# A change to a kernel

A Trainium2 kernel in raw Bass for eight cores. Each change is traced through the code before it is run; then its result is given, and at the end why.

## The reference

~~~python
import jax, jax.numpy as jnp
from jax import lax
import numpy as np
D_MODEL = 1024
BATCH = 8
SEQ = 8192
DEPTH = 1
DEC_BATCH = 16
DEC_SEQ = 32
PAST_LEN = 2048
CHUNK = 64
SGU_CHUNK = 128
N_SGU_HEADS = 4
SGU_WIDTH = D_MODEL // 2
SGU_HEAD_DIM = SGU_WIDTH // N_SGU_HEADS
N_CONV_GROUPS = 4
CONV_WIDTH = D_MODEL // 2
CONV_K = 3
MIX_WIDTH = SGU_WIDTH + CONV_WIDTH
IN_PROJ = 2 * SGU_WIDTH + 3 * CONV_WIDTH
N_MEM = 256
N_MEM_HEADS = 4
MEM_HEAD_DIM = D_MODEL // N_MEM_HEADS
D_FF = -(-8 * D_MODEL // (3 * 256)) * 256
ALPHA = (2.0 * DEPTH) ** 0.25
BETA = (8.0 * DEPTH) ** -0.25
LN_EPS = 1e-5
kernel_name = 'hybrid_sgu_shortconv_memxattn_step'
def _layernorm(x, g, b):
    xf = x.astype(jnp.float32)
    mu = jnp.mean(xf, axis=-1, keepdims=True)
    xc = xf - mu
    var = jnp.mean(jnp.square(xc), axis=-1, keepdims=True)
    return (xc * lax.rsqrt(var + LN_EPS) * g + b).astype(x.dtype)
def _chunk_mask(n):
    idx = jnp.arange(n) // CHUNK
    return idx[None, :] <= idx[:, None]
def _sgu_prompt(u, v, w_s, b_s):
    bsz, s = v.shape[0], v.shape[1]
    n = s // SGU_CHUNK
    w = jnp.where(_chunk_mask(SGU_CHUNK)[None], w_s, 0.0).astype(v.dtype)
    vc = v.reshape(bsz, n, SGU_CHUNK, N_SGU_HEADS, SGU_HEAD_DIM)
    mixed = jnp.einsum('hij,bnjhc->bnihc', w, vc) + b_s.T[None, None, :, :, None]
    return u * mixed.reshape(u.shape)
def _sgu_sample(u, v, w_s, b_s):
    t = v.shape[1]
    w = jnp.where(_chunk_mask(t)[None], w_s[:, :t, :t], 0.0).astype(v.dtype)
    mixed = jnp.einsum('hij,bjhc->bihc', w, v) + b_s[:, :t].T[None, :, :, None]
    return u * mixed
def _layer(x, conv_prev, mem_k, mem_v, sgu_fn,
           w_in, sgu_ln_g, sgu_ln_b, w_s, b_s, w_conv, w_out, ln_mix_g, ln_mix_b,
           w_q, w_mem_o, ln_mem_g, ln_mem_b,
           w_gate, w_up, w_down, ln_ffn_g, ln_ffn_b):
    bsz, s, _ = x.shape
    z = x @ w_in
    u, v, gb, gc, xin = jnp.split(
        z, np.cumsum([SGU_WIDTH, SGU_WIDTH, CONV_WIDTH, CONV_WIDTH]).tolist(), axis=-1)
    u = u.reshape(bsz, s, N_SGU_HEADS, SGU_HEAD_DIM)
    v = _layernorm(v.reshape(bsz, s, N_SGU_HEADS, SGU_HEAD_DIM), sgu_ln_g, sgu_ln_b)
    a_out = sgu_fn(u, v, w_s, b_s).reshape(bsz, s, SGU_WIDTH)
    cx = gc * xin
    cat = jnp.concatenate([conv_prev, cx], axis=1)
    conv = (cat[:, 0:s] * w_conv[0] + cat[:, 1:s + 1] * w_conv[1]
            + cat[:, 2:s + 2] * w_conv[2])
    conv_state = cat[:, -(CONV_K - 1):]
    b_out = gb * conv
    mix = jnp.concatenate([a_out, b_out], axis=-1) @ w_out
    x = _layernorm(ALPHA * x + mix, ln_mix_g, ln_mix_b)
    q = (x @ w_q).reshape(bsz, s, N_MEM_HEADS, MEM_HEAD_DIM)
    sc = jnp.einsum('bshd,bmhd->bhsm', q, mem_k).astype(jnp.float32) * (MEM_HEAD_DIM ** -0.5)
    p = jax.nn.softmax(sc, axis=-1).astype(x.dtype)
    o = jnp.einsum('bhsm,bmhd->bshd', p, mem_v).reshape(bsz, s, D_MODEL)
    x = _layernorm(ALPHA * x + o @ w_mem_o, ln_mem_g, ln_mem_b)
    f = (jax.nn.silu(x @ w_gate) * (x @ w_up)) @ w_down
    x = _layernorm(ALPHA * x + f, ln_ffn_g, ln_ffn_b)
    return x, conv_state, v
def setup_inputs(seed: int = 0) -> dict:
    key = jax.random.key(seed)
    ks = iter(jax.random.split(key, 40))
    nrm = lambda shape, scale: jax.random.normal(next(ks), shape, jnp.float32) * scale
    gain = lambda shape: 1.0 + nrm(shape, 0.01)
    L = DEPTH
    return {
        'x_prompt': nrm((BATCH, SEQ, D_MODEL), 1.0),
        'x_sample': nrm((DEC_BATCH, DEC_SEQ, D_MODEL), 1.0),
        'cache_mem_k': nrm((L, DEC_BATCH, N_MEM, N_MEM_HEADS, MEM_HEAD_DIM), 1.0),
        'cache_mem_v': nrm((L, DEC_BATCH, N_MEM, N_MEM_HEADS, MEM_HEAD_DIM), BETA),
        'state_conv': nrm((L, DEC_BATCH, CONV_K - 1, CONV_WIDTH), 1.0),
        'mem_prompt': nrm((BATCH, N_MEM, D_MODEL), 1.0),
        'w_in': nrm((L, D_MODEL, IN_PROJ), D_MODEL ** -0.5),
        'sgu_ln_g': gain((L, N_SGU_HEADS, SGU_HEAD_DIM)),
        'sgu_ln_b': nrm((L, N_SGU_HEADS, SGU_HEAD_DIM), 0.01),
        'w_s': nrm((L, N_SGU_HEADS, SGU_CHUNK, SGU_CHUNK), SGU_CHUNK ** -0.5),
        'b_s': gain((L, N_SGU_HEADS, SGU_CHUNK)),
        'w_conv': nrm((L, CONV_K, CONV_WIDTH), CONV_K ** -0.5),
        'w_out': nrm((L, MIX_WIDTH, D_MODEL), BETA * MIX_WIDTH ** -0.5),
        'ln_mix_g': gain((L, D_MODEL)),
        'ln_mix_b': nrm((L, D_MODEL), 0.01),
        'w_q': nrm((L, D_MODEL, D_MODEL), D_MODEL ** -0.5),
        'w_mem_k': nrm((L, D_MODEL, D_MODEL), D_MODEL ** -0.5),
        'w_mem_v': nrm((L, D_MODEL, D_MODEL), BETA * D_MODEL ** -0.5),
        'w_mem_o': nrm((L, D_MODEL, D_MODEL), BETA * D_MODEL ** -0.5),
        'ln_mem_g': gain((L, D_MODEL)),
        'ln_mem_b': nrm((L, D_MODEL), 0.01),
        'w_gate': nrm((L, D_MODEL, D_FF), D_MODEL ** -0.5),
        'w_up': nrm((L, D_MODEL, D_FF), D_MODEL ** -0.5),
        'w_down': nrm((L, D_FF, D_MODEL), BETA * D_FF ** -0.5),
        'ln_ffn_g': gain((L, D_MODEL)),
        'ln_ffn_b': nrm((L, D_MODEL), 0.01),
    }
def reference(x_prompt, x_sample, cache_mem_k, cache_mem_v, state_conv, mem_prompt,
              w_in, sgu_ln_g, sgu_ln_b, w_s, b_s, w_conv, w_out, ln_mix_g, ln_mix_b,
              w_q, w_mem_k, w_mem_v, w_mem_o, ln_mem_g, ln_mem_b,
              w_gate, w_up, w_down, ln_ffn_g, ln_ffn_b):
    hp, hs = x_prompt, x_sample
    bp = x_prompt.shape[0]
    mk_p, mv_p, cv_p, cv_s, sv_s = [], [], [], [], []
    for l in range(DEPTH):
        shared = (w_in[l], sgu_ln_g[l], sgu_ln_b[l], w_s[l], b_s[l], w_conv[l], w_out[l],
                  ln_mix_g[l], ln_mix_b[l], w_q[l], w_mem_o[l], ln_mem_g[l], ln_mem_b[l],
                  w_gate[l], w_up[l], w_down[l], ln_ffn_g[l], ln_ffn_b[l])
        mk = (mem_prompt @ w_mem_k[l]).reshape(bp, N_MEM, N_MEM_HEADS, MEM_HEAD_DIM)
        mv = (mem_prompt @ w_mem_v[l]).reshape(bp, N_MEM, N_MEM_HEADS, MEM_HEAD_DIM)
        pad = jnp.zeros((bp, CONV_K - 1, CONV_WIDTH), hp.dtype)
        hp, cp, _ = _layer(hp, pad, mk, mv, _sgu_prompt, *shared)
        hs, cs, vs = _layer(hs, state_conv[l], cache_mem_k[l], cache_mem_v[l], _sgu_sample, *shared)
        mk_p.append(mk); mv_p.append(mv); cv_p.append(cp); cv_s.append(cs); sv_s.append(vs)
    mem_k_prompt = jnp.stack(mk_p)
    mem_v_prompt = jnp.stack(mv_p)
    conv_prompt = jnp.stack(cv_p)
    conv_sample = jnp.stack(cv_s)
    sgu_v_sample = jnp.stack(sv_s)
    return (hp, hs, mem_k_prompt, mem_v_prompt, conv_prompt, conv_sample, sgu_v_sample)
~~~

## The kernel

This version passes the check below. Parts that the changes do not touch are left out, as marked.

~~~python
import contextlib
import heapq
import numpy as np
import concourse.bass as bass
import concourse.mybir as mybir
# ... lines 6 to 11 stand in the diff
DFF = 2816
NF = DFF // 128
ALPHA = 2.0 ** 0.25
EPS = 1e-5
NCORES = 8
TT = 512
T_DMA = 3
# ... lines 19 to 35 left out
        self.bank = None
# ... lines 37 to 45 left out
    def rearrange(self, *a, **k):
        return View(self.lease, self.steps + (("rearrange", a, k),))
    def bitcast(self, *a, **k):
        return View(self.lease, self.steps + (("bitcast", a, k),))
# ... lines 50 to 68 left out
        self.fn = fn
# ... lines 70 to 76 left out
        self.dur = dur
# ... lines 78 to 85 left out
        self.table = table
        self.leases = []
class Sched:
# ... lines 89 to 97 left out
    def op(self, eng, fn, reads=(), writes=(), dma=None, dur=0.1, nbytes=0, pkt=8, table=None, dprio=0.0):
        o = Op(eng, fn, dma, dur, self.prio + dprio, nbytes, pkt, len(self.ops), table)
        deps = []
        for b in reads:
            deps.extend(b.writers)
            if b.excl:
                deps.extend(r for r in b.readers if r.eng != eng)
        for b in writes:
            deps.extend(b.writers)
            deps.extend(b.readers)
        seen = set()
        for d in deps:
            if d is o or id(d) in seen:
                continue
            seen.add(id(d))
            o.deps.append(d)
        for b in reads:
            b.readers.append(o)
        for b in writes:
            if b.readers:
                b.writers = [o]
                b.readers = []
            else:
                b.writers.append(o)
        for b in {id(b): b for b in list(reads) + list(writes)}.values():
            if b.lease is not None:
                b.lease.ops.append(o)
                o.leases.append(b.lease)
        self.ops.append(o)
        return o
    def settle(self):
# ... lines 129 to 136 left out
        first = {}
# ... lines 138 to 151 left out
    def order(self):
# ... lines 153 to 158 left out
        table = None
# ... lines 160 to 226 left out
        while ev:
# ... lines 228 to 275 left out
            else:
                occ = o.dur
                if e == "scalar" and o.table is not None:
                    if table is not None and o.table != table:
                        occ += 1.4
                    table = o.table
# ... lines 282 to 294 left out
    def emit(self, final_wait_eng="sync"):
# ... lines 296 to 331 left out
        with contextlib.ExitStack() as st:
            sems = {e: st.enter_context(nc.semaphore("s_" + e)) for e in COMPUTE}
            dsems = {s: st.enter_context(nc.semaphore("d_" + s)) for s in streams}
            block = st.enter_context(nc.Block())
            for e in QUEUES:
# ... lines 337 to 339 left out
                def body(eng, ops=ops, e=e):
# ... lines 341 to 343 left out
                    for o in ops:
# ... lines 345 to 348 left out
                        for s, c in o.dmadeps.items():
# ... lines 350 to 352 left out
                        inst = o.fn(view if o.leases else eng)
# ... lines 354 to 357 left out
                    if e == final_wait_eng:
                        for s, c in total.items():
                            if dwaited.get(s, 0) < c:
                                eng.wait_ge(dsems[s], c)
                getattr(block, e)(body)
A_PIECES = ["in_v"] + ["in_c%d" % m for m in range(4)] + ["out0", "out1"]
B_PIECES = ["gu%d" % j for j in range(NF // 2)] + ["d%d_%d" % (h, k) for h in range(2) for k in range(3)]
# ... lines 365 to 370 stand in the diff
def piece_cols(name):
    return 3072 if name in ("d0_2", "d1_2") else 4096
def build(NT, debug=False):
    nc = bass.Bass("TRN2", target_bir_lowering=False)
    SEQ = NT * TT
# ... lines 376 to 379 left out
    xp = din("x_prompt", [SEQ, D])
    xpT = din("x_prompt_t", [128, NT, 8, TT])
    xs = din("x_sample", [64, D])
    xsT = din("x_sample_t", [128, 8, 64])
    kT = din("mem_k_t", [3, 128, 8, 256])
    vS_in = din("v_sample", [2, 128, 2, D])
    wp = din("w_pieces", [len(W_PIECES), 128, 4096])
# ... lines 387 to 392 left out
    ln_g = [din("ln_mix_g", [1, D]), din("ln_mem_g", [1, D]), din("ln_ffn_g", [1, D])]
    ln_b = [din("ln_mix_b", [1, D]), din("ln_mem_b", [1, D]), din("ln_ffn_b", [1, D])]
    yp = dout("y_prompt", [SEQ, D])
    ys = dout("y_sample", [64, D])
    mk_o = dout("mem_k_prompt", [256, D])
    mv_o = dout("mem_v_prompt", [256, D])
    cvp_o = dout("conv_prompt", [128, 8])
# ... lines 400 to 406 stand in the diff
        def T(name, shape, dt):
            return st.enter_context(nc.sbuf_tensor(name, shape, dt))
        banks = [st.enter_context(nc.psum_tensor("bank%d" % i, [128, 512], F32)) for i in range(8)]
        S = Sched(nc, banks, {"A": range(8), "B": range(8)})
        op = S.op
        B = {}
        def buf(name, excl=False):
            if name not in B:
                B[name] = Buf(name, excl)
            return B[name]
        NRA, NRB = 3, 4
        ring = {"A": [T("ra%d" % i, [128, 4096], BF16) for i in range(NRA)],
                "B": [T("rb%d" % i, [128, 4096], BF16) for i in range(NRB)]}
# ... lines 420 to 435 stand in the diff
        biasT = T("biasT", [128, 4, 128], F32)
# ... lines 437 to 442 stand in the diff
        halo_p = T("halo_p", [128, 4, 2], F32)
        mhalf = T("mhalf", [128, 4], F32)
        NST = 11
        stat = [T("stat%d" % i, [128, 4 if i in (8, 9) else 2, 6], F32) for i in range(NST)]
        mv = [T("mv%d" % i, [128, 4, 2], F32) for i in range(NST)]
# ... lines 448 to 460 stand in the diff
        def c_mm(n, cols):
            return n * max(0.056, (cols + 6) / 2400.0)
        def c_v(cols):
# ... lines 464 to 466 left out
        def V(fn, reads, writes, cols, **k):
            return op("vector", fn, reads, writes, dur=c_v(cols), **k)
        def A(fn, reads, writes, cols, **k):
            return op("scalar", fn, reads, writes, dur=c_a(cols), **k)
        def P(fn, reads, writes, dur, **k):
            return op("gpsimd", fn, reads, writes, dur=dur, **k)
        def MM(items, reads, writes, cols):
            items = list(items)
            def fn(e):
                for (o_, l_, r_, s_, p_) in items:
                    i_ = e.matmul(o_, lhsT=l_, rhs=r_, start=s_, stop=p_)
                return i_
            return op("tensor", fn, reads, writes, dur=c_mm(len(items), cols))
        ctr = {}
        def rot(name, n):
            i = ctr.get(name, 0)
            ctr[name] = i + 1
            return i % n
        rctr = {"A": 0, "B": 0}
        stored = set()
        pinned = set()
        def slot(r):
            n = NRA if r == "A" else NRB
            while (r, rctr[r] % n) in pinned:
                rctr[r] += 1
            i = rctr[r] % n
            rctr[r] += 1
            return i, ring[r][i], buf("ring%s%d" % (r, i))
        def store(name, src, b, stream, nco=4096):
            dst = wsc[sidx[name]]
            op("sync", lambda e: e.dma_start(out=dst[:, 0:nco], in_=src[:, 0:nco]), [b], [buf("wsc_" + name)],
               dma=stream, nbytes=256 * nco, dprio=0.05)
            stored.add(name)
# ... lines 500 to 524 stand in the diff
        op("sync", lambda e: e.dma_start(out=tmp[0][:], in_=wsT.rearrange("j h i -> j (h i)")), [], [buf("tmp0")], dma="c1", nbytes=1 << 18)
        op("sync", lambda e: e.dma_start(out=sg[0][:], in_=bsr.to_broadcast([128, 512])), [], [buf("sg0")], dma="c2", nbytes=1 << 18)
        for z in range(2):
            op("gpsimd", lambda e, z=z: e.dma_start(out=WTS[z * 32:(z + 1) * 32, :, z * 32:(z + 1) * 32], in_=wsT_s),
# ... lines 529 to 532 left out
        def load_x_rows(c, s):
            op("gpsimd", lambda e: e.dma_start(out=c.x[s], in_=xp[c.t * TT + s * 128:c.t * TT + (s + 1) * 128, :]),
               [], c.bx[s][:1], dma="xr%d_%d" % (c.t, s), nbytes=1 << 19, pkt=4)
        def flip_x(c, s):
            j = rot("xb", NXB)
            V(lambda e: e.tensor_copy(out=xb[j][:], in_=c.x[s]), c.bx[s][:1], [buf("xb%d" % j)], 1024)
            flip(xb[j][:], buf("xb%d" % j), 128, 8, c.F0[:, :, s * 128:(s + 1) * 128], buf(c.pre + "F0_%d" % s), c.pl)
        def load_x(t, after=()):
# ... lines 541 to 551 left out
        bk, bb = bank("A")
# ... lines 553 to 557 left out
        bk, bb = bank("A")
# ... lines 559 to 568 left out
        def sgu_v(bk, bb, SP, emit_out):
# ... lines 570 to 573 left out
            for h in range(4):
                V(lambda e, h=h: e.bn_aggr(out=mv[i][0:SP, h, :], in_=stat[i][0:SP, h, :]),
                  [buf("stat%d" % i)], [buf("mv%d" % i)], 6)
            rsqrt_stats(i, SP, 4)
            V(lambda e: e.scalar_tensor_tensor(out=nm[i][0:SP, :], in0=mv[i][0:SP, :, 0], scalar=-1.0, in1=rs[i][0:SP, :],
                                               op0=ALU.mult, op1=ALU.mult), [buf("mv%d" % i), buf("rs%d" % i)], [buf("nm%d" % i)], 4)
            for h in range(4):
                emit_out(i, h)
        def resid(bk, bb, xv, bx, half, SP, i):
            sl = slice(half * 512, (half + 1) * 512)
            V(lambda e: e.scalar_tensor_tensor(out=xv[:, sl], in0=xv[:, sl], scalar=ALPHA, in1=bk[0:SP, :],
                                               op0=ALU.mult, op1=ALU.add), [bb, bx[half]], [bx[half]], 512)
            V(lambda e: e.bn_stats(out=stat[i][0:SP, half, :], in_=xv[:, sl]), [bx[half]], [buf("stat%d" % i)], 512)
        def ln_apply(xv, bx, SP, li, i):
            V(lambda e: e.bn_aggr(out=mv[i][0:SP, 0, :], in_=stat[i][0:SP, 0:2, :].rearrange("p a b -> p (a b)")),
              [buf("stat%d" % i)], [buf("mv%d" % i)], 12)
            rsqrt_stats(i, SP, 1)
            V(lambda e: e.scalar_tensor_tensor(out=xv, in0=xv, scalar=mv[i][0:SP, 0, 0:1], in1=lng[li][0:SP, :],
# ... lines 592 to 614 stand in the diff
        def prompt_tile(t):
            c = Tile()
            c.sample = False
            c.t = t
            c.pre, c.F0, c.F1, c.vh, c.hold, c.pl = "", F0, F1, vh, False, "A"
            i = t % 2
            c.x = [xbuf[i][:, s, :] for s in range(4)]
            c.bx = [[buf("x%d_%d" % (i, s))] * 2 for s in range(4)]
            c.y = [yp[t * TT + s * 128:t * TT + (s + 1) * 128, :] for s in range(4)]
            return c
        def in_proj_v(c, rg, brg, parts=None):
            parts = parts or [(0, 8, brg)]
            if c.sample:
                bk, bb = bank(c.pl)
                for k0, k1, bp in parts:
                    MM([(bk[0:64, :], FS0[:, k, :], rg[:, k * 512:(k + 1) * 512], k == 0, k == 7) for k in range(k0, k1)],
# ... lines 631 to 653 left out
        def in_proj_c(c, m, rg, brg):
            w0 = 8 + 3 * m
            if c.sample:
                FT, bF, n, nseg, L = FS0, [buf("FS0")], 64, 2, 32
                bk, bb = bank(c.pl)
                MM([(bk[:, g * 64:(g + 1) * 64], rg[:, k * 512 + g * 128:k * 512 + (g + 1) * 128], FT[:, k, :], k == 0, k == 7)
                    for g in range(4) for k in range(8)], bF + [brg], [bb], 64)
                pxin, pgc, pgb, pu = [(bk[:, g * 64:(g + 1) * 64], bb) for g in range(4)]
                dst, b_dst = FS1, [buf("FS1_%d" % (4 + m)), buf("FS1_%d" % m)]
                gain, bias = None, biasS[:, m, None, :]
            else:
                FT, bF, n, nseg, L = c.F0, [buf(c.pre + "F0_%d" % s) for s in range(4)], TT, 1, TT
                dst, b_dst = c.F1, [buf(c.pre + "F1_%d" % (4 + m)), buf(c.pre + "F1_%d" % m)]
                def proj(g):
                    bk, bb = bank(c.pl)
                    MM([(bk[:], rg[:, k * 512 + g * 128:k * 512 + (g + 1) * 128], FT[:, k, :], k == 0, k == 7) for k in range(8)],
                       bF + [brg], [bb], 512)
                    return bk[:], bb
                pxin = proj(0)
# ... lines 673 to 681 stand in the diff
                  [buf("small")], [bcx], 4)
            else:
                A(lambda e: e.activation(out=cx3[:, 0, 0:2], in_=halo_p[:, m, :], func=AF.Copy), [buf("halo_p%d" % m), buf("halo_p")], [bcx], 2)
                pgc = proj(1)
            V(lambda e: e.tensor_tensor(out=cx3[:, :, 2:2 + L], in0=pgc[0].rearrange("p (g l) -> p g l", g=nseg),
                                        in1=xs_.rearrange("p (g l) -> p g l", g=nseg), op=ALU.mult), [pgc[1], bxi], [bcx], n)
            if c.sample:
                A(lambda e: e.activation(out=hal_s[:, 4 * m:4 * m + 4].rearrange("p (b r) -> p b r", b=2), in_=cx3[:, :, L:L + 2], func=AF.Copy),
                  [bcx], [buf("hal_s")], 4)
            else:
                A(lambda e: e.activation(out=halo_p[:, m, :], in_=cx3[:, 0, L:L + 2], func=AF.Copy), [bcx], [buf("halo_p%d" % m)], 2)
            A(lambda e: e.activation(out=ac3, in_=cx3[:, :, 0:L], func=AF.Copy, scale=smallT[:, w0:w0 + 1]), [bcx, buf("small")], [bac], n)
            for k in (1, 2):
                V(lambda e, k=k: e.scalar_tensor_tensor(out=ac3, in0=cx3[:, :, k:k + L], scalar=smallT[:, w0 + k:w0 + k + 1], in1=ac3,
                                                        op0=ALU.mult, op1=ALU.add), [bcx, bac, buf("small")], [bac], n)
# ... lines 697 to 708 left out
            MM([(bk[:, s * 128:(s + 1) * 128], c.vh[:, s, m * 128:(m + 1) * 128], WT[:, m, :], True, True) for s in range(4)],
               [buf(c.pre + "vh%d" % s) for s in range(4)] + [buf("WT")], [bb], 128)
            k = rot("tmp", 2)
            V(lambda e: e.scalar_tensor_tensor(out=tmp[k][:].rearrange("p (s i) -> p s i", s=4), in0=bk[:].rearrange("p (s i) -> p s i", s=4),
                                               scalar=smallT[:, m:m + 1], in1=biasT[:, m, None, :].to_broadcast([128, 4, 128]),
                                               op0=ALU.mult, op1=ALU.add), [bb, buf("small"), buf("biasT")], [buf("tmp%d" % k)], 512)
            pu = proj(3)
            V(lambda e: e.tensor_tensor(out=dst[:, m, :], in0=tmp[k][:], in1=pu[0], op=ALU.mult), [buf("tmp%d" % k), pu[1]], [b_dst[1]], 512)
        def out_half(c, half, rg, brg, li):
            if c.sample:
                if half == 0:
                    c.st = 10
                bk, bb = bank("A")
                src, b_src = ((FS1, [buf("FS1_%d" % k) for k in range(8)]), (FSq, [buf("FSq0"), buf("FSq1")]))[li]
                MM([(bk[0:64, :], src[:, k, :], rg[:, k * 512:(k + 1) * 512], k == 0, k == 7) for k in range(8)], b_src + [brg], [bb], 512)
                resid(bk, bb, xS[:], [buf("xS0"), buf("xS1")], half, 64, c.st)
# ... lines 725 to 731 stand in the diff
                MM([(bk[:], c.F1[:, k, s * 128:(s + 1) * 128], rg[:, k * 512:(k + 1) * 512], k == 0, k == 7) for k in range(8)],
                   [buf(c.pre + "F1_%d" % k) for k in range(8)] + [brg], [bb], 512)
                i = s
                bx = c.bx[s]
                resid(bk, bb, c.x[s], bx, half, 128, i)
                if half == 1:
                    ln_apply(c.x[s], bx[:1], 128, li, i)
                    if not c.hold:
# ... lines 740 to 746 stand in the diff
                    bk, bb = bank("A")
                    cc = ch % 4
                    MM([(bk[:], rg[:, k * 512 + cc * 128:k * 512 + (cc + 1) * 128], F0[:, k, :], k == 0, k == 7) for k in range(8)],
                       [buf("F0_%d" % s) for s in range(4)] + [brg], [bb], 512)
                    A(lambda e, bk=bk, ch=ch: e.activation(out=F1[:, ch, :], in_=bk[:], func=AF.Exp, scale=1.0 / 16.0),
                      [bb], [buf("F1_%d" % ch)], 512, table="exp")
                norm_p(F1, "F1_", h, TT)
        def norm_p(FT, bn, h, n):
            bk, bb = bank("A")
            MM([(bk[:, 0:n], ones_bf[:], FT[:, 2 * h + mc, :], mc == 0, mc == 1) for mc in range(2)],
               [buf("ones"), buf(bn + str(2 * h)), buf(bn + str(2 * h + 1))], [bb], n)
            A(lambda e: e.activation(out=rden[:, 0:n], in_=bk[:, 0:n], func=AF.Ln), [bb], [buf("rden")], n, table="exp")
            A(lambda e: e.activation(out=rden[:, 0:n], in_=rden[:, 0:n], func=AF.Exp, scale=-1.0), [buf("rden")], [buf("rden")], n, table="exp")
# ... lines 760 to 771 stand in the diff
                  [bb, buf("sg%d" % i)], [buf("hS")], 128)
# ... lines 773 to 789 stand in the diff
                if kp == 0:
                    if half == 0:
                        c.st = 10
                    c.dbk = bank("A")
                bk, bb = c.dbk
                MM([(bk[0:64, :], hS[:, k, :], rg[:, (k - k0) * 512:(k - k0 + 1) * 512], k == 0, k == NF - 1) for k in range(k0, k1)],
                   [buf("hS"), brg], [bb], 512)
                if kp == 2:
                    bx = [buf("xS0"), buf("xS1")]
                    resid(bk, bb, xS[:], bx, half, 64, c.st)
                    if half == 1:
                        ln_apply(xS[:], bx, 64, 2, c.st)
                        op("sync", lambda e: e.dma_start(out=ys, in_=xS[:]), bx, [], dma="o_s", nbytes=1 << 18)
                return
            if kp == 0:
                c.dbk = [bank("B") for _ in range(4)]
            for s in range(4):
                bk, bb = c.dbk[s]
                MM([(bk[:], hT[:, k, s * 128:(s + 1) * 128], rg[:, (k - k0) * 512:(k - k0 + 1) * 512], k == 0, k == NF - 1) for k in range(k0, k1)],
                   [buf("hT%d" % k) for k in range(k0, k1)] + [brg], [bb], 512)
                if kp == 2:
                    bx = c.bx[s]
                    resid(bk, bb, c.x[s], bx, half, 128, 4 + s)
# ... lines 813 to 819 stand in the diff
        FSq = hv[:, 10240:10752].rearrange("p (k n) -> p k n", k=8)
        KT, memT = [fv[:, i * 2048:(i + 1) * 2048].rearrange("p (k m) -> p k m", k=8) for i in range(2)]
        VT = vh.rearrange("p s n -> p (s n)").rearrange("p (k m) -> p k m", k=8)
        KS = [hv[:, i * 2048:(i + 1) * 2048].rearrange("p (k m) -> p k m", k=8) for i in range(2)]
        VS = [hv[:, 4096 + i * 2048:4096 + (i + 1) * 2048].rearrange("p (c d) -> p c d", c=2) for i in range(2)]
        kst = [hS.rearrange("p f n -> p (f n)")[:, i * 512:(i + 1) * 512] for i in range(2)] + [hv[:, 10752:11264]]
        mslot = {}
        def fill(name):
            r = "B" if name == "n1" else "A"
            i, dst, b = slot(r)
            pinned.add((r, i))
            mslot[name] = (dst, b, i)
            return dst, b
        def evac(dst, src, bb, b_dst, cols, i):
            if i % 2 or i == 4:
                A(lambda e: e.activation(out=dst, in_=src, func=AF.Copy), [bb], [b_dst], cols)
            else:
                V(lambda e: e.tensor_copy(out=dst, in_=src), [bb], [b_dst], cols)
        def mem_proj(pn, half, dsto, dT, b_dT, own=()):
            rg, brg = piece("B", "%s%d" % (pn, half), 0, 0.0)
            for mc in range(2):
# ... lines 841 to 847 stand in the diff
                   dma="o_kv%d" % j, nbytes=1 << 18, pkt=2)
                i = rot("kst", 3)
                A(lambda e, bk=bk, i=i: e.activation(out=kst[i], in_=bk[:], func=AF.Copy), [bb], [buf("kst%d" % i)], 512)
                flip(kst[i], buf("kst%d" % i), 128, 4, dT[:, half * 4:half * 4 + 4, mc * 128:(mc + 1) * 128], b_dT, "B", own)
        def fold_m(hp):
            rg, brg = piece("B", "qT%d" % hp, 0, 0.0)
            dst, b_dst = fill("m%d" % hp)
            for kc in range(8):
                bk, bb = bank("B")
                MM([(bk[:, i * 256:(i + 1) * 256], rg[:, (2 * i + dc) * 1024 + kc * 128:(2 * i + dc) * 1024 + (kc + 1) * 128],
                     KT[:, 4 * hp + 2 * i + dc, :], dc == 0, dc == 1) for i in range(2) for dc in range(2)],
                   [brg, buf("KT%d" % hp)], [bb], 256)
                evac(dst[:, kc * 512:(kc + 1) * 512], bk[:], bb, b_dst, 512, kc % 4 + 1)
            store("m%d" % hp, dst, b_dst, "wM%d" % hp)
        def fold_n(half, rg, brg):
            dst, b_dst = fill("n%d" % half)
# ... lines 864 to 927 left out
        def first_A(cS, c, c1):
# ... lines 929 to 1005 left out
            for half in range(2):
                at(0.73 + 0.06 * half)
                rg, brg = piece("B", "mo%d" % half, 0, 0.0)
# ... lines 1009 to 1013 left out
        def rest_A(c):
            for hp in range(2):
                S.prio = 0.9 + 0.1 * hp
                scores(c, hp, *mslot["m%d" % hp][0:2])
# ... lines 1018 to 1032 stand in the diff
                    rg, brg = piece("B", "d%d_%d" % (half, kp), t)
                    for c in tiles:
                        down(c, half, kp, rg, brg)
        cS = Tile()
        cS.sample = True
        cS.pl = "B"
        cS.t = -1
        for t in range(NT):
            tiles = [prompt_tile(t)]
            if t == 0:
                S.prio = -1.0
                op("gpsimd", lambda e: e.dma_start(out=FS0[:], in_=xsT), [], [buf("FS0")], dma="xst", nbytes=1 << 17, pkt=1, dprio=-0.55)
                op("sync", lambda e: e.dma_start(out=xin[0][0:64, :], in_=sgg_i.to_broadcast([64, 512])), [], [buf("xin0")], dma="c4", nbytes=1 << 17)
                op("sync", lambda e: e.dma_start(out=xin[1][0:64, :], in_=sgb_i.to_broadcast([64, 512])), [], [buf("xin1")], dma="c5", nbytes=1 << 17)
                c1 = prompt_tile(1)
                c1.pre, c1.F0, c1.F1, c1.vh, c1.hold, c1.pl = "q", F0e, F1e, vhe, True, "B"
                first_A(cS, tiles[0], c1)
                tiles = [cS] + tiles
            elif t == 1:
                tiles = [c1]
# ... lines 1053 to 1075 left out
def make_in_maps(inputs, NT):
    f = lambda a: np.ascontiguousarray(np.asarray(a, dtype=np.float32))
    w_in = f(inputs["w_in"][0])
    def kpn(w):
        k, n = w.shape
        return w.reshape(k // 128, 128, n).transpose(1, 0, 2).reshape(128, -1)
    pieces = np.zeros((len(W_PIECES), 128, 4096), np.float32)
    def put(name, w):
        a = kpn(w)
        pieces[W_PIECES.index(name), :, :a.shape[1]] = a
    put("in_v", w_in[:, 512:1024])
    for m in range(4):
        put("in_c%d" % m, np.concatenate([w_in[:, o + m * 128:o + (m + 1) * 128] for o in (2048, 1536, 1024, 0)], axis=1))
    wqT = f(inputs["w_q"][0]).T
    for h in range(2):
        sl = slice(h * 512, (h + 1) * 512)
        put("out%d" % h, f(inputs["w_out"][0])[:, sl])
        put("mk%d" % h, f(inputs["w_mem_k"][0])[:, sl])
        put("mv%d" % h, f(inputs["w_mem_v"][0])[:, sl])
        put("mo%d" % h, f(inputs["w_mem_o"][0])[:, sl])
        put("qT%d" % h, wqT[sl, :])
        put("q%d" % h, f(inputs["w_q"][0])[:, sl])
        for k in range(3):
            put("d%d_%d" % (h, k), f(inputs["w_down"][0])[k * 1024:(k + 1) * 1024, sl])
# ... lines 1100 to 1106 stand in the diff
    shared = {
        "w_pieces": pieces,
        "w_s_t": np.ascontiguousarray(w_s.transpose(2, 0, 1)),
        "w_s_t_s": np.ascontiguousarray(w_s[:, :32, :32].transpose(2, 0, 1)),
# ... lines 1111 to 1114 left out
    for n in ("ln_mix_g", "ln_mix_b", "ln_mem_g", "ln_mem_b", "ln_ffn_g", "ln_ffn_b"):
        shared[n] = f(inputs[n][0]).reshape(1, D)
    small0 = np.concatenate([f(inputs["sgu_ln_g"][0]).reshape(4, 128).T, f(inputs["sgu_ln_b"][0]).reshape(4, 128).T,
                             f(inputs["w_conv"][0]).reshape(3, 4, 128).transpose(2, 1, 0).reshape(128, 12)], axis=1)
    in_maps = []
    for c in range(NCORES):
        m = dict(shared)
        x = f(inputs["x_prompt"][c, :NT * TT])
# ... lines 1123 to 1148 left out
    return tuple(np.ascontiguousarray(o.astype(np.float32)) for o in outs)
def kernel(**inputs):
    return run(inputs, 16)
~~~

## The check

Each version is built for the chip and then run in the instruction-level simulator with its race detector on. The run must end, and the outputs must be finite and agree with the reference within bounds. A version can fail by a data race, a semaphore race, a deadlock, NaN or inf, wrong values, a read of memory that it has not written, or a refusal by the build. The simulator fills memory that was never written with NaN and refuses most reads of bytes that still belong to an earlier tile.

## Change 1, to the kernel above

~~~diff
--- before.py
+++ after.py
@@ -6,6 +6,7 @@
 from concourse.bass_utils import run_bass_kernel_spmd
 F32 = mybir.dt.float32
 BF16 = mybir.dt.bfloat16
+FP16 = mybir.dt.float16
 AF = mybir.ActivationFunctionType
 ALU = mybir.AluOpType
 D = 1024
@@ -365,6 +366,7 @@
 PRE_PIECES = ["mk0", "mk1", "mv0", "mv1", "qT0", "qT1", "q0", "q1", "mo0", "mo1"]
 W_PIECES = A_PIECES + PRE_PIECES + B_PIECES
 KV_PIECES = ["m0", "m1", "n0", "n1"]
+SUM_PIECES = ["gs%d" % j for j in range(NF // 2)]
 STORE_AT = {"in_v": 2, "in_c0": 2, "in_c1": 2, "in_c2": 2, "in_c3": 2, "out0": 2, "out1": 2}
 STORE_AT.update({"gu%d" % j: j % 2 for j in range(NF // 2)})
 STORE_AT.update({"d%d_%d" % (h, k): 1 for h in range(2) for k in range(3)})
@@ -400,7 +402,7 @@
     cvs_o = dout("conv_sample", [128, 16])
     sv_o = dout("sgu_v_sample", [64, 512])
     widx = {n: i for i, n in enumerate(W_PIECES)}
-    SP_PIECES = A_PIECES + B_PIECES + KV_PIECES
+    SP_PIECES = A_PIECES + B_PIECES + KV_PIECES + SUM_PIECES
     sidx = {n: i for i, n in enumerate(SP_PIECES)}
     wsc = nc.dram_tensor("wsc", [len(SP_PIECES), 128, 4096], BF16, kind="Internal").ap()
     with contextlib.ExitStack() as st:
@@ -420,16 +422,16 @@
         xbuf = [T("xbuf%d" % i, [128, 4, D], F32) for i in range(2)]
         F0 = T("F0", [128, 8, TT], BF16)
         F1 = T("F1", [128, 8, TT], BF16)
-        F2 = T("F2", [128, 8, TT], BF16)
+        F2 = T("F2", [128, 8, TT], FP16)
         hT = T("hT", [128, NF, TT], BF16)
         NXB = 3
         xb = [T("xb%d" % i, [128, D], BF16) for i in range(NXB)]
         vh = T("vh", [128, 4, 512], BF16)
         xin = [T("xin%d" % i, [128, TT], F32) for i in range(2)]
         cx = [T("cx%d" % i, [128, TT + 4], F32) for i in range(2)]
-        acc = [T("acc%d" % i, [128, TT], F32) for i in range(2)]
         tmp = [T("tmp%d" % i, [128, TT], F32) for i in range(2)]
-        sg = [T("sg%d" % i, [128, TT], F32) for i in range(2)]
+        NSG = 4
+        sg = [T("sg%d" % i, [128, TT], F32) for i in range(NSG)]
         rden = T("rden", [128, TT], F32)
         lng = [T("lng%d" % i, [128, D], F32) for i in range(3)]
         lnb = [T("lnb%d" % i, [128, D], F32) for i in range(3)]
@@ -437,6 +439,7 @@
         biasS = T("biasS", [128, 4, 32], F32)
         ones_bf = T("ones_bf", [128, 128], BF16)
         ident = T("ident", [128, 128], BF16)
+        ident16 = T("ident16", [128, 128], FP16)
         WT = T("WT", [128, 4, 128], BF16)
         WTS = T("WTS", [64, 4, 64], BF16)
         smallT = T("smallT", [128, 36], F32)
@@ -448,13 +451,17 @@
         ve = [T("ve%d" % i, [128, 4], F32) for i in range(NST)]
         rs = [T("rs%d" % i, [128, 4], F32) for i in range(NST)]
         nm = [T("nm%d" % i, [128, 4], F32) for i in range(NST)]
-        xS = T("xS", [64, D], F32)
-        vS = T("vS", [64, 512], BF16)
-        FS0 = T("FS0", [128, 8, 64], BF16)
-        FS1 = T("FS1", [128, 8, 64], BF16)
-        FS2 = T("FS2", [128, 8, 64], BF16)
+        early_t = T("early", [128, 2560], F32)
+        early = early_t[:].bitcast(BF16)
+        xS = early_t[0:64, 0:1024]
+        vS = early[0:64, 2048:2560]
+        FS0, FS1 = [early[:, 2560 + i * 512:3072 + i * 512].rearrange("p (k n) -> p k n", k=8) for i in range(2)]
+        FS2 = early[:, 2048:2560].bitcast(FP16).rearrange("p (k n) -> p k n", k=8)
+        hS = early[:, 3584:4992].rearrange("p (f n) -> p f n", f=NF)
+        EARLY = ["xS0", "xS1", "vS", "FS0", "FS2", "hS", "kst0", "kst1"] + ["FS1_%d" % k for k in range(8)]
+        TB = [early[:, i * 1024:(i + 1) * 1024].bitcast(FP16).rearrange("p (k n) -> p k n", k=4) for i in range(3)]
+        s5 = [early_t[:, 1536 + i * 512:2048 + i * 512] for i in range(2)]
         guard_t = T("guard", [1, 1], F32)
-        hS = T("hS", [128, NF, 64], BF16)
         def bank(p):
             le = Lease(p)
             return View(le), Buf("bank", True, le)
@@ -500,25 +507,30 @@
         def piece(r, name, t, dprio=-0.35):
             i, dst, b = slot(r)
             nco = piece_cols(name)
+            gu = name[:2] == "gu"
             if name in stored:
                 src = wsc[sidx[name]]
+                if gu:
+                    nco = 3072
                 op("sync", lambda e: e.dma_start(out=dst[:, 0:nco], in_=src[:, 0:nco]), [buf("wsc_" + name)], [b],
                    dma="r%s%d" % (r, i), nbytes=256 * nco, dprio=dprio)
             else:
                 src = wp[widx[name]]
-                op("gpsimd", lambda e: e.dma_start(out=dst[:, 0:nco], in_=src[:, 0:nco]), [], [b],
+                to = dst[:].bitcast(FP16) if gu else dst
+                op("gpsimd", lambda e: e.dma_start(out=to[:, 0:nco], in_=src[:, 0:nco]), [], [b],
                    dma="f%s%d" % (r, i), nbytes=512 * nco, pkt=16, dprio=dprio)
                 if t == 0:
                     buf("ld_" + name).writers = [S.ops[-1]]
                 if name in sidx and t >= STORE_AT.get(name, 0):
-                    store(name, dst, b, "w%s%d" % (r, i), nco)
-            return dst, b
+                    store(name, dst, b, "w%s%d" % (r, i), 3072 if gu else nco)
+            return (dst[:].bitcast(FP16) if gu else dst), b
         S.prio = -2.0
         P(lambda e: e.memset(ones_bf[:], 1.0), [], [buf("ones")], 0.3)
         P(lambda e: e.memset(mhalf[:], -0.5), [], [buf("mhalf")], 0.3)
         P(lambda e: e.memset(ident[:], 0.0), [], [buf("ident")], 0.3)
         P(lambda e: e.affine_select(out=ident[:], in_=ident[:], compare_op=ALU.not_equal, fill=1.0, base=0,
                                     pattern=[[-1, 128]], channel_multiplier=1), [buf("ident")], [buf("ident")], 0.5)
+        P(lambda e: e.tensor_copy(out=ident16[:], in_=ident[:]), [buf("ident")], [buf("ident16")], 0.3)
         P(lambda e: e.memset(halo_p[:], 0.0), [], [buf("halo_p")], 0.3)
         P(lambda e: e.memset(WTS[:], 0.0), [], [buf("WTS")], 0.3)
         op("sync", lambda e: e.dma_start(out=smallT[:], in_=small), [], [buf("small")], dma="c0", nbytes=1 << 14)
@@ -592,23 +604,25 @@
                                                op0=ALU.subtract, op1=ALU.mult), bx + [buf("mv%d" % i), buf("lng%d" % li)], bx, 1024)
             V(lambda e: e.scalar_tensor_tensor(out=xv, in0=xv, scalar=rs[i][0:SP, 0:1], in1=lnb[li][0:SP, :],
                                                op0=ALU.mult, op1=ALU.add), bx + [buf("rs%d" % i), buf("lnb%d" % li)], bx, 1024)
-        def flip(src, b_src, SP, n, dst, b_dst, pl, own=()):
+        def flip(src, b_src, SP, n, dst, b_dst, pl, own=(), ty=BF16):
             bk, bb = bank(pl)
-            pv = bk[:].bitcast(BF16)
+            pv = bk[:].bitcast(ty)
             W = SP if SP < 128 else 128
+            unit, b_unit = (ident, "ident") if ty is BF16 else (ident16, "ident16")
             def fn(e):
                 for c in range(n):
-                    i_ = e.transpose(pv[:, c * W:(c + 1) * W], src[:, c * 128:(c + 1) * 128], ident[0:SP, 0:SP])
+                    i_ = e.transpose(pv[:, c * W:(c + 1) * W], src[:, c * 128:(c + 1) * 128], unit[0:SP, 0:SP])
                 return i_
-            op("tensor", fn, [b_src, buf("ident")], [bb], dur=0.07 * n)
+            op("tensor", fn, [b_src, buf(b_unit)], [bb], dur=0.07 * n)
             A(lambda e: e.activation(out=dst, in_=pv[:, 0:n * W].rearrange("p (c i) -> p c i", c=n), func=AF.Copy), [bb], [b_dst] + list(own), n * W)
-        def to_feature(xv, bx, SP, dst, b_dst, on_pe, pl="A"):
+        def to_feature(xv, bx, SP, dst, b_dst, on_pe, pl="A", ty=BF16, own=()):
             j = rot("xb", NXB)
-            A(lambda e: e.activation(out=xb[j][0:SP, :], in_=xv, func=AF.Copy), bx, [buf("xb%d" % j)], 1024)
+            row = xb[j][0:SP, :].bitcast(ty)
+            A(lambda e: e.activation(out=row, in_=xv, func=AF.Copy), bx, [buf("xb%d" % j)], 1024)
             if on_pe:
-                flip(xb[j][0:SP, :], buf("xb%d" % j), SP, 8, dst, b_dst, pl)
+                flip(row, buf("xb%d" % j), SP, 8, dst, b_dst, pl, own, ty)
             else:
-                op("scalar", lambda e: e.dma_start_transpose(out=dst, in_=xb[j][0:SP, :]), [buf("xb%d" % j)], [b_dst],
+                op("scalar", lambda e: e.dma_start_transpose(out=dst, in_=row), [buf("xb%d" % j)], [b_dst],
                    dma="tr%d" % j, nbytes=1 << 19, pkt=4)
         class Tile:
             pass
@@ -673,9 +687,10 @@
             j = rot("cx", 2)
             xs_ = xin[j][:, 0:n]
             cx3 = cx[j][:, 0:nseg * (L + 2)].rearrange("p (g l) -> p g l", g=nseg)
-            ac = acc[j][:, 0:n]
+            ac = xs_
             ac3 = ac.rearrange("p (g l) -> p g l", g=nseg)
-            bxi, bcx, bac = buf("xin%d" % j), buf("cx%d" % j), buf("acc%d" % j)
+            bxi, bcx = buf("xin%d" % j), buf("cx%d" % j)
+            bac = bxi
             A(lambda e: e.activation(out=xs_, in_=pxin[0], func=AF.Copy), [pxin[1]], [bxi], n)
             if c.sample:
                 A(lambda e: e.activation(out=cx3[:, :, 0:2], in_=smallT[:, 20 + 4 * m:24 + 4 * m].rearrange("p (b r) -> p b r", b=2), func=AF.Copy),
@@ -725,7 +740,7 @@
                 if half == 1:
                     ln_apply(xS[:], [buf("xS0"), buf("xS1")], 64, li, c.st)
                     d_, b_ = ((FS0, "FS0"), (FS2, "FS2"))[li]
-                    to_feature(xS[:], [buf("xS0"), buf("xS1")], 64, d_[:], buf(b_), True, "B")
+                    to_feature(xS[:], [buf("xS0"), buf("xS1")], 64, d_[:], buf(b_), True, "B", FP16 if li else BF16, [buf("vS")] if li else [])
                 return
             for s in range(4):
                 bk, bb = bank("A")
@@ -740,7 +755,7 @@
                         to_tile(c, s, li)
         def to_tile(c, s, li):
             d_, b_ = ((F0, "F0_%d"), (F2, "F2_%d"))[li]
-            to_feature(c.x[s], c.bx[s][:1], 128, d_[:, :, s * 128:(s + 1) * 128], buf(b_ % s), c.t < T_DMA, "B" if li else "A")
+            to_feature(c.x[s], c.bx[s][:1], 128, d_[:, :, s * 128:(s + 1) * 128], buf(b_ % s), c.t < T_DMA, "B" if li else "A", FP16 if li else BF16)
         def scores(c, hp, rg, brg):
             for h in (2 * hp, 2 * hp + 1):
                 for ch in (2 * h, 2 * h + 1):
@@ -760,12 +775,15 @@
             for mc in range(2):
                 V(lambda e, mc=mc: e.tensor_tensor(out=FT[:, 2 * h + mc, :], in0=FT[:, 2 * h + mc, :], in1=rden[:, 0:n], op=ALU.mult),
                   [buf("rden"), buf(bn + str(2 * h + mc))], [buf(bn + str(2 * h + mc))], n)
+        def plain(g, f2, k):
+            b_ = ((0, 1), (3, 2))[g][k // 4]
+            return slice(b_ * 1024 + (k % 4) * 256 + f2 * 128, b_ * 1024 + (k % 4) * 256 + (f2 + 1) * 128)
         def gate_up(c, j, rg, brg):
             if c.sample:
                 bk, bb = bank("A")
-                MM([(bk[:, g * 64:(g + 1) * 64], rg[:, k * 512 + g * 128:k * 512 + (g + 1) * 128], FS2[:, k, :], k == 0, k == 7)
+                MM([(bk[:, g * 64:(g + 1) * 64], rg[:, plain(g // 2, g % 2, k)], FS2[:, k, :], k == 0, k == 7)
                     for g in range(4) for k in range(8)], [buf("FS2"), brg], [bb], 64)
-                i = rot("sg", 2)
+                i = rot("sg", NSG)
                 A(lambda e: e.activation(out=sg[i][:, 0:128], in_=bk[:, 0:128], func=AF.Silu), [bb], [buf("sg%d" % i)], 128, table="silu")
                 V(lambda e: e.tensor_tensor(out=hS[:, 2 * j:2 * j + 2, :], in0=bk[:, 128:256].rearrange("p (f n) -> p f n", f=2),
                                             in1=sg[i][:, 0:128].rearrange("p (f n) -> p f n", f=2), op=ALU.mult),
@@ -773,17 +791,69 @@
                 return
             for f2 in range(2):
                 bks = []
-                for g in (f2, 2 + f2):
+                for g in range(2):
                     bk, bb = bank("B")
-                    MM([(bk[:], rg[:, k * 512 + g * 128:k * 512 + (g + 1) * 128], F2[:, k, :], k == 0, k == 7) for k in range(8)],
+                    MM([(bk[:], rg[:, plain(g, f2, k)], F2[:, k, :], k == 0, k == 7) for k in range(8)],
                        [buf("F2_%d" % s) for s in range(4)] + [brg], [bb], 512)
                     bks.append((bk, bb))
                 (bg, bbg), (bu, bbu) = bks
-                i = rot("sg", 2)
+                i = rot("sg", NSG)
                 f = 2 * j + f2
                 A(lambda e, bg=bg, i=i: e.activation(out=sg[i][:], in_=bg[:], func=AF.Silu), [bbg], [buf("sg%d" % i)], 512, table="silu")
                 V(lambda e, bu=bu, i=i, f=f: e.tensor_tensor(out=hT[:, f, :], in0=bu[:], in1=sg[i][:], op=ALU.mult),
                   [bbu, buf("sg%d" % i)], [buf("hT%d" % f)], 512)
+        def weight_sums(j, rg, brg):
+            i, raw, b = slot("B")
+            w = [rg[:, i_ * 1024:(i_ + 1) * 1024] for i_ in range(4)]
+            a11, a12, a22, a21 = w
+            dst = raw[:].bitcast(FP16)
+            s1, s2, s3, s4 = [dst[:, i_ * 1024:(i_ + 1) * 1024] for i_ in range(4)]
+            for o_, x_, y_, f_ in ((s1, a21, a22, ALU.add), (s3, a11, a21, ALU.subtract), (s2, s1, a11, ALU.subtract), (s4, a12, s2, ALU.subtract)):
+                V(lambda e, o_=o_, x_=x_, y_=y_, f_=f_: e.tensor_tensor(out=o_, in0=x_, in1=y_, op=f_), [brg] + ([b] if f_ is ALU.subtract else []), [b], 512)
+            store("gs%d" % j, raw, b, "wB%d" % i)
+            return dst, b
+        H1, H2 = slice(0, 256), slice(256, 512)
+        F2b = [buf("F2_%d" % s) for s in range(4)]
+        def row_sums(first):
+            t1, t3, t4 = TB
+            own = [buf(n) for n in EARLY] if first else []
+            b11, b12, b21, b22 = F2[:, 0:4, H1], F2[:, 0:4, H2], F2[:, 4:8, H1], F2[:, 4:8, H2]
+            for o_, x_, y_, r_, w_ in ((t1, b12, b11, F2b, [buf("T1")] + own), (t3, b22, b12, F2b[2:], [buf("T3")]),
+                                       (b12, b22, t1, F2b[2:] + [buf("T1")], F2b[2:]), (t4, b21, b12, F2b, [buf("T4")])):
+                V(lambda e, o_=o_, x_=x_, y_=y_: e.tensor_tensor(out=o_, in0=x_, in1=y_, op=ALU.subtract), r_, w_, 512)
+        def gate_up_7(c, j, rg, brg, sm, bsm):
+            t1, t3, t4 = TB
+            b11, t2, b21, b22 = F2[:, 0:4, H1], F2[:, 0:4, H2], F2[:, 4:8, H1], F2[:, 4:8, H2]
+            a11, a12, a22 = [rg[:, i * 1024:(i + 1) * 1024] for i in range(3)]
+            s1, s2, s3, s4 = [sm[:, i * 1024:(i + 1) * 1024] for i in range(4)]
+            (ba, bba), (bb, bbb) = bank("B"), bank("B")
+            def prod(bk, w, x, reads, writes, first):
+                items = [(bk[:, f * 256:(f + 1) * 256], w[:, k * 256 + f * 128:k * 256 + (f + 1) * 128], x[:, k, :], first and f == 0 and k == 0)
+                         for f in range(2) for k in range(4)]
+                def fn(e):
+                    for o_, l_, r_, s_ in items:
+                        i_ = e.matmul(o_, lhsT=l_, rhs=r_, start=s_, stop=True, skip_group_check=True)
+                    return i_
+                op("tensor", fn, reads, writes, dur=c_mm(8, 256))
+            i5, ia, ib = rot("s5", 2), rot("sg", NSG), rot("sg", NSG)
+            b5, bsa, bsb = buf("s5_%d" % i5), buf("sg%d" % ia), buf("sg%d" % ib)
+            pair = lambda x: x.rearrange("p (f n) -> p f n", f=2)
+            bh = [buf("hT%d" % f) for f in (2 * j, 2 * j + 1)]
+            prod(bb, s1, t1, [bsm, buf("T1")], [bbb, bba], True)
+            A(lambda e: e.activation(out=s5[i5], in_=bb[:], func=AF.Copy), [bbb], [b5], 512)
+            prod(ba, a11, b11, [brg] + F2b[:2], [bba], True)
+            A(lambda e: e.activation(out=bb[:], in_=ba[:], func=AF.Copy), [bba], [bbb], 512)
+            prod(ba, a12, b21, [brg] + F2b[:2], [bba], False)
+            prod(bb, s2, t2, [bsm] + F2b[2:], [bbb], False)
+            A(lambda e: e.activation(out=sg[ia][:], in_=ba[:], func=AF.Silu), [bba], [bsa], 512, table="silu")
+            V(lambda e: e.tensor_tensor(out=ba[:], in0=bb[:], in1=s5[i5], op=ALU.add), [bbb, b5], [bba], 512)
+            prod(bb, s3, t3, [bsm, buf("T3")], [bbb], False)
+            prod(ba, s4, b22, [bsm] + F2b[2:], [bba], False)
+            V(lambda e: e.tensor_tensor(out=s5[i5], in0=bb[:], in1=s5[i5], op=ALU.add), [bbb, b5], [b5], 512)
+            A(lambda e: e.activation(out=sg[ib][:], in_=ba[:], func=AF.Silu), [bba], [bsb], 512, table="silu")
+            prod(bb, a22, t4, [brg, buf("T4")], [bbb], False)
+            V(lambda e: e.tensor_tensor(out=hT[:, 2 * j:2 * j + 2, H1], in0=pair(bb[:]), in1=pair(sg[ia][:]), op=ALU.mult), [bbb, bsa], bh, 512)
+            V(lambda e: e.tensor_tensor(out=hT[:, 2 * j:2 * j + 2, H2], in0=pair(s5[i5]), in1=pair(sg[ib][:]), op=ALU.mult), [b5, bsb], bh, 512)
         def down(c, half, kp, rg, brg):
             k0, k1 = kp * 8, min(NF, kp * 8 + 8)
             if c.sample:
@@ -813,7 +883,7 @@
                     if half == 1:
                         ln_apply(c.x[s], bx[:1], 128, 2, 4 + s)
                         op("sync", lambda e, s=s: e.dma_start(out=c.y[s], in_=c.x[s]), bx[:1], [], dma="y%d_%d" % (c.t % 2, s), nbytes=1 << 19, pkt=4)
-        fv = F2.rearrange("p f n -> p (f n)")
+        fv = F2.rearrange("p f n -> p (f n)").bitcast(BF16)
         hv = hT.rearrange("p f n -> p (f n)")
         F0e, F1e = [hv[:, i * 4096:(i + 1) * 4096].rearrange("p (k n) -> p k n", k=8) for i in range(2)]
         vhe = hv[:, 8192:10240].rearrange("p (s n) -> p s n", s=4)
@@ -841,7 +911,7 @@
                 bk, bb = bank("B")
                 MM([(bk[:], memT[:, k, mc * 128:(mc + 1) * 128], rg[:, k * 512:(k + 1) * 512], k == 0, k == 7) for k in range(8)],
                    [buf("memT"), brg], [bb], 512)
-                j = rot("sg", 2)
+                j = rot("sg", NSG)
                 V(lambda e, bk=bk, j=j: e.tensor_copy(out=sg[j][:], in_=bk[:]), [bb], [buf("sg%d" % j)], 512)
                 op("scalar", lambda e, j=j, mc=mc: e.dma_start(
                     out=dsto[mc * 128:(mc + 1) * 128, half * 512:(half + 1) * 512], in_=sg[j][:]), [buf("sg%d" % j)], [],
@@ -1018,15 +1088,29 @@
             for half in range(2):
                 S.prio = 1.1 + 0.1 * half
                 out_half(c, half, *mslot["n%d" % half][0:2], 1)
+        def sums_piece(j):
+            dst, b = piece("B", "gs%d" % j, 1)
+            return dst[:].bitcast(FP16), b
         def run_B(tiles, t):
             n = NF // 2
             for j in range(n):
                 S.prio = t + 1.0 + 0.6 * j / n
                 if j == 7:
                     pinned.clear()
-                rg, brg = piece("B", "gu%d" % j, t)
+                name = "gu%d" % j
+                kept = name in stored
+                rg, brg = piece("B", name, t)
+                if t == 0:
+                    for c in tiles:
+                        gate_up(c, j, rg, brg)
+                    if name in stored:
+                        weight_sums(j, rg, brg)
+                    continue
+                if j == 0:
+                    row_sums(t == 1)
+                sm, bsm = sums_piece(j) if kept else weight_sums(j, rg, brg)
                 for c in tiles:
-                    gate_up(c, j, rg, brg)
+                    gate_up_7(c, j, rg, brg, sm, bsm)
             for half in range(2):
                 for kp in range(3):
                     S.prio = t + 1.6 + 0.2 * half + 0.06 * kp
@@ -1100,7 +1184,8 @@
     wg, wu = f(inputs["w_gate"][0]), f(inputs["w_up"][0])
     for j in range(NF // 2):
         sl = slice(j * 256, (j + 1) * 256)
-        put("gu%d" % j, np.concatenate([wg[:, sl], wu[:, sl]], axis=1))
+        blocks = [kpn(w) for w in (wg[0:512, sl], wg[512:1024, sl], wu[512:1024, sl], wu[0:512, sl])]
+        pieces[W_PIECES.index("gu%d" % j)] = np.concatenate(blocks, axis=1)
     def featT(x, n):
         return f(x).reshape(n, 8, 128).transpose(2, 1, 0)
     w_s = f(inputs["w_s"][0])
~~~

### Trace

1. The diff, hunk by hunk.
- `FP16` and `SUM_PIECES` (11 names `gs0..gs10`) are added; `wsc` gains 11 rows.
- `F2` becomes FP16; `acc` goes; `sg` grows from 2 to 4; `ident16` is new.
- `xS`, `vS`, `FS0..2` and `hS` become slices of `early_t` [128, 2560] F32. `TB` (T1, T3, T4) and `s5` alias the same bytes.
- `piece` loads `gu` as FP16 and stores or reloads 3072 columns.
- `flip` and `to_feature` take a dtype and `own`.
- `in_proj_c` puts `ac` in `xin`.
- `gate_up` uses block indices through `plain`; `weight_sums`, `row_sums` and `gate_up_7` are new.
- `fv` is bitcast to BF16; `mem_proj` rotates over 4 `sg`; `run_B` takes the new path from t = 1; the host packs `gu` as four blocks.

2. Space. Removed: `acc` 4096 B, plus 4096 + 1024 + 3·1024 + 2816 = 11008 B for the sample tensors. Added: `sg` 4096, `early` 10240, `ident16` 256. The net is -512 B per partition, so no growth arises.

3. Is the seven-product algebra right? Blocks are a11 = wg low, a12 = wg high, a22 = wu high, a21 = wu low. Sums: s1 = a21+a22, s3 = a11-a21, s2 = s1-a11, s4 = a12-s2. Rows: t1 = b12-b11, t3 = b22-b12, t2 = b22-t1 (in place over b12), t4 = b21-t2, the negative of the usual one. Hence the last product is added: `prod(bb, a22, t4, ..., False)`. Gate H1 = a11b11+a12b21 in `ba`. `bb` = P1+s2t2, then `ba` = that + P5 + s4b22, gate H2. `bb`+s3t3+P5 is up H2, and `bb`+s3t3+a22t4 is up H1. Every sign agrees.

4. Do the PSUM flags hold? `start` is true only at f = 0, k = 0 of the first product into each bank. The Trainium skill's PSUM page says it clears the bits of the whole bank on the written quadrants. So the f = 1 half, columns 256..511, overwrites at k = 0 and accumulates afterward; all 512 columns end with bits set. ScalarE then writes P1 into `bb` and VectorE writes U2+P5 into `ba`. Such writes leave bits alone, and the next product accumulates on them where bits are set. Both banks had a full product before, so seeding works. The adds read one PSUM tensor and one SBUF tensor, which is legal, and outputs to PSUM are F32.

5. Bank ordering in `gate_up_7`: the copy reads `bba`, writes `bbb`; `prod(ba, a12...)` writes `bba` after that reader; `prod(bb, s3...)` writes `bbb` after the VectorE read. Each crossing names its bank buffer. `hT` is written under `bh` for both halves, and `down` reads the same names.

6. Pieces and slots. At t = 0, even j stores 3072 columns of a11, a12, a22, then `weight_sums` reads the fresh four-block slot and stores `gs`. Odd j is fresh at t = 1: `kept` is computed before `piece`, so sums are made from all four blocks. From t = 2 everything is `kept`, so a21 is never read from a reloaded slot. The sum slot is the next one of four, never `rg`. The `[b]` read on subtractions chains s1, s3, s2, s4.

7. `plain`: g = 0 gives blocks 0 and 1, g = 1 gives 3 then 2; within a block (k % 4)·256 + f2·128 matches `kpn` of [512, 256]. The host order is the same four blocks.

8. `ac` aliasing `xin`: the multiply reads `bxi`, and the later activation writes `bac = bxi`; the WAR edge is generated. FP16 transposes use `ident16`, written by gpsimd under `buf("ident16")`, which `flip` reads. FS2 shares bytes with vS, and the FP16 sample call passes `[buf("vS")]` as `own`, closing that overlap.

9. Now the early region, in bf16 columns: xS 0..2047 on partitions 0..63, vS/FS2 2048..2559, FS0 2560..3071, FS1 3072..3583, hS 3584..4991. T1 is 0..1023, T3 1024..2047, T4 2048..3071, s5 3072..5119. Thus T3 covers exactly the second half of xS. Which ops order each new tenant behind the old ones at t = 1?
- T1 writes `[buf("T1")] + own`, with all of EARLY: ordered after every sample reader, the `ys` DMA included, since that DMA reads `bx` = xS0, xS1.
- T2 reads T1, T4 reads F2b whose last writer is T2: both follow T1.
- s5 is written after a product that reads T1: ordered.
- T3 is `(t3, b22, b12, F2b[2:], [buf("T3")])`. It reads only F2_2 and F2_3 and writes only T3. Neither T1 nor xS1 is among its dependencies.

10. Does queue order save T3? `Sched.order` reorders by priority and readiness; T1 and T3 have equal priority (2.0 at j = 0), but an unready T1 does not make T3 unready through any printed dependency. The body of `order` is left out, though its event loop and `prio + dprio` show that trace order is not issue order.

11. Can T3 be ready first? It needs F2_2 and F2_3 of tile 1, whose writes wait for tile 1's second norm and for the t = 0 `gate_up` reads (priority up to about 1.55). The sample's xS lives until `down` with half 1, kp 2 (priority 1.92), then two residual ops, the norm, and `op("sync", ... out=ys, in_=xS[:])`. The Trainium skill gives a DMA about 2 µs of fixed cost. `rest_A` sets priorities 0.9 to 1.2, though its call for c1 is left out. Six t = 0 down pieces are still arriving as casting loads, so tile 1's second norm can end while they run. T1 then waits for `ys`, and T3, with only F2 to wait for, can go ahead and write xS columns 512..1023 while the sync DMA still reads them, or before the last norm touches them.

12. Later tiles: T3's write at t ≥ 2 waits for its own product readers through `buf("T3")`, so only the first use is exposed. The early-phase uses of `fv` as BF16 keep their byte positions.

13. Weighing. The algebra, flags, pieces and slots close. One edge is missing: T3 against xS1 and the `ys` store at t = 1. It becomes visible only if the scheduler finds T3 ready before T1, which the dependencies permit and the pipeline overlap favours; the exact order is not printed. If it is met, the first sign is expected to be unordered access between VectorE's T3 write and the output DMA's read, or with the xS ops. If the schedule happens to keep T1 first, the version would pass. The forecast leans to a data race.

Verdict before the run: it fails with a data race (chance of passing: 46 in 100).

### Result

The version produced NaN or inf.

~~~text
NonfiniteError: early has 252 nan elements, 0.76904296875%
~~~

## Trying a fix

Steps 9 and 11 found it. In `early`, 252 NaN at 0.76904296875% means 32768 elements, one [128, 256] `t3[:, k, :]`: float32 `xS` written over T3 on 64 partitions, likely by the residual or norm. T3 needs T1's ordering; reading `buf("T1")` supplies it, as for T2.

~~~diff
--- before.py
+++ after.py
@@ -819,5 +819,5 @@
             own = [buf(n) for n in EARLY] if first else []
             b11, b12, b21, b22 = F2[:, 0:4, H1], F2[:, 0:4, H2], F2[:, 4:8, H1], F2[:, 4:8, H2]
-            for o_, x_, y_, r_, w_ in ((t1, b12, b11, F2b, [buf("T1")] + own), (t3, b22, b12, F2b[2:], [buf("T3")]),
+            for o_, x_, y_, r_, w_ in ((t1, b12, b11, F2b, [buf("T1")] + own), (t3, b22, b12, F2b[2:] + [buf("T1")], [buf("T3")]),
                                        (b12, b22, t1, F2b[2:] + [buf("T1")], F2b[2:]), (t4, b21, b12, F2b, [buf("T4")])):
                 V(lambda e, o_=o_, x_=x_, y_=y_: e.tensor_tensor(out=o_, in0=x_, in1=y_, op=ALU.subtract), r_, w_, 512)
~~~

T1 already waits for every name in `EARLY`, the `ys` store included. With T3 behind T1, all the new tenants of `early` follow the sample's last use, since T4 and `s5` already did. No bytes or slots are added, and no cycle arises, because T1 does not read T3 of its tile. The remaining risk is a fault that this NaN hid, in the FP16 values or the PSUM seeding; the trace's algebra makes that less likely. Chance of passing: 83 in 100.

The patched version passed the check.

The patched version passed, which confirms T1's edge as the missing order; it was not run on a chip. The count of 32768 follows from the percentage; that it is one [128, 256] slice of `t3` is an inference, since the message gives no shape and a [64, 512] half of `xS` has as many elements. A finite FP16 pair read as float32 is never NaN, which favours the slice. The patch cures the fault. The edge also stands at tiles after t = 1, where `xS` is gone, so T3 gives up running ahead of T1 there.

## Why change 1 failed

The rule comes from the code: `op` makes edges only from the buffers named in `reads` and `writes`, and sharing bytes makes none. Before the change `xS` was a tensor of its own, so no missing name could let another tenant into its bytes. A chip running this VectorE order would be harmed too: the overwriting is in the program.

The trace in hindsight. Steps 9 to 11 found the missing edge correctly, and step 11 even names a T3 write "before the last norm touches them". Step 13 went wrong in expecting "unordered access between VectorE's T3 write and the output DMA's read, or with the xS ops".

It was not checked that T3, the residual and the norm are all `V` ops. The Trainium skill's PSUM page calls VectorE's queue strict FIFO, so their issue order is the queue's, and with T3 first and a wait between them the norm destroys its data without a race. The product on `t3` follows T1 through `prod(bb, s1, t1, ...)` and `bbb`, hence follows the `ys` store; it is ordered, and merely reads the wrong tenant. The DMA conflict needs T3 after the norm, an order the result speaks against.

Decoding F32 low halves as FP16 would then have pointed to NaN before the run. `order` is mostly left out, so the exact placement was not certain.

To carry over. When separate buffers become aliases, give every first write of a new tenant an edge, direct or through another op, to all old tenants of its bytes. Where both tenants' writers share one in-order queue and a wait orders them, follow which bytes survive and how the next reader's dtype decodes them, rather than assuming a race report.
